# Rescheduling of the attention phase: differential-head RMS statistics moved to GpSimd, new issue-order edges around the softmaxes and weight splits, longer normalisation lag

A Trainium2 kernel in Tile, reviewed for correctness before it was run.

## The reference

~~~python
import math
import jax, jax.numpy as jnp
from jax import lax
import numpy as np
D_MODEL = 1024
BATCH = 1
SEQ = 512
DEPTH = 1
HEAD_DIM = 64
SWA_HEADS = 8
SWA_KV_HEADS = 2
SWA_GROUP = SWA_HEADS // SWA_KV_HEADS
WINDOW = 128
DIFF_HEADS = 4
DIFF_VDIM = 2 * HEAD_DIM
BLOCK = 128
D_FF = 2816
CONV_WIDTH = 3
RMS_EPS = 1e-6
NEG_INF = -1e30
SWA_Q = SWA_HEADS * HEAD_DIM
SWA_KV = SWA_KV_HEADS * HEAD_DIM
DIFF_QK = DIFF_HEADS * 2 * HEAD_DIM
DIFF_V = DIFF_HEADS * DIFF_VDIM
IN_COLS = SWA_Q + 2 * SWA_KV + 2 * DIFF_QK + DIFF_V + 2 * D_MODEL
kernel_name = "hybrid_swa_sink_diffattn_alibi_convffn_adaln"
def _rmsnorm(x, g):
    xf = x.astype(jnp.float32)
    y = xf * lax.rsqrt(jnp.mean(xf * xf, axis=-1, keepdims=True) + RMS_EPS)
    return (y * g.astype(jnp.float32)).astype(x.dtype)
def _alibi_slopes(n):
    return jnp.array([2.0 ** (-8.0 * (i + 1) / n) for i in range(n)], dtype=jnp.float32)
def _sliding_window_attention(q, k, v, sinks, slopes):
    b, s, _, d = q.shape
    nb = s // BLOCK
    qb = q.reshape(b, nb, BLOCK, SWA_KV_HEADS, SWA_GROUP, d)
    def with_prev(t):
        tb = t.reshape(b, nb, BLOCK, SWA_KV_HEADS, d)
        prev = jnp.concatenate([jnp.zeros_like(tb[:, :1]), tb[:, :-1]], axis=1)
        return jnp.concatenate([prev, tb], axis=2)
    kb, vb = with_prev(k), with_prev(v)
    scores = jnp.einsum('bnqkgd,bnskd->bnkgqs', qb, kb).astype(jnp.float32) * (d ** -0.5)
    qi = jnp.arange(BLOCK)[:, None]
    kj = jnp.arange(2 * BLOCK)[None, :]
    delta = qi + BLOCK - kj
    key_pos = jnp.arange(nb)[:, None, None] * BLOCK - BLOCK + kj[None]
    valid = (delta >= 0) & (delta < WINDOW) & (key_pos >= 0)
    bias = -slopes[:, :, None, None] * delta.astype(jnp.float32)
    scores = jnp.where(valid[None, :, None, None], scores + bias, NEG_INF)
    sink = jnp.broadcast_to(sinks.astype(jnp.float32).reshape(SWA_KV_HEADS, SWA_GROUP, 1, 1),
                            scores.shape[:-1] + (1,))
    probs = jax.nn.softmax(jnp.concatenate([scores, sink], axis=-1), axis=-1)[..., :-1]
    out = jnp.einsum('bnkgqs,bnskd->bnqkgd', probs.astype(v.dtype), vb)
    return out.reshape(b, s, SWA_HEADS * d)
def _diff_attention(q, k, v, lam, lam_init, subln_g, slopes):
    b, s = q.shape[:2]
    nb = s // BLOCK
    qb = jnp.moveaxis(q.reshape(b, nb, BLOCK, DIFF_HEADS, 2, HEAD_DIM), 1, 0)
    key_pos = jnp.arange(s)
    scale = HEAD_DIM ** -0.5
    def block_fn(args):
        qblk, n = args
        scores = jnp.einsum('bqhmd,bshmd->bhmqs', qblk, k).astype(jnp.float32) * scale
        q_pos = n * BLOCK + jnp.arange(BLOCK)
        delta = q_pos[:, None] - key_pos[None, :]
        scores = scores - slopes[:, None, None, None] * delta.astype(jnp.float32)
        scores = jnp.where(delta >= 0, scores, NEG_INF)
        p = jax.nn.softmax(scores, axis=-1)
        a = p[:, :, 0] - lam * p[:, :, 1]
        return jnp.einsum('bhqs,bshe->bqhe', a.astype(v.dtype), v)
    out = lax.map(block_fn, (qb, jnp.arange(nb)))
    out = jnp.moveaxis(out, 0, 1).reshape(b, s, DIFF_HEADS, DIFF_VDIM)
    out = _rmsnorm(out, subln_g) * (1.0 - lam_init)
    return out.reshape(b, s, DIFF_V)
def _conv_ffn(h, w_up, conv_w, conv_b, w_down):
    u = h @ w_up
    a, g = jnp.split(u, 2, axis=-1)
    s = a.shape[1]
    ap = jnp.pad(a, ((0, 0), (CONV_WIDTH - 1, 0), (0, 0)))
    a = ap[:, 0:s] * conv_w[0] + ap[:, 1:s + 1] * conv_w[1] + ap[:, 2:s + 2] * conv_w[2] + conv_b
    return (jax.nn.gelu(a, approximate=False) * g) @ w_down
def setup_inputs(seed: int = 0) -> dict:
    key = jax.random.key(seed)
    ks = jax.random.split(key, 20)
    nrm = lambda k, shape, s: jax.random.normal(k, shape, jnp.float32) * s
    D = D_MODEL
    return {
        "x": nrm(ks[0], (BATCH, SEQ, D), 1.0),
        "c": nrm(ks[1], (BATCH, D), 1.0),
        "w_ada": nrm(ks[2], (DEPTH, D, 6 * D), 0.5 * D ** -0.5),
        "b_ada": nrm(ks[3], (DEPTH, 6 * D), 0.02),
        "norm1_g": 1.0 + nrm(ks[4], (DEPTH, D), 0.02),
        "w_in": nrm(ks[5], (DEPTH, D, IN_COLS), D ** -0.5),
        "swa_sinks": nrm(ks[6], (DEPTH, SWA_HEADS), 1.0),
        "diff_lambda": nrm(ks[7], (DEPTH, 4, HEAD_DIM), 0.1),
        "diff_subln_g": 1.0 + nrm(ks[8], (DEPTH, DIFF_VDIM), 0.02),
        "w_branch_swa": nrm(ks[9], (DEPTH, SWA_Q, D), SWA_Q ** -0.5),
        "w_branch_diff": nrm(ks[10], (DEPTH, DIFF_V, D), DIFF_V ** -0.5),
        "w_out": nrm(ks[11], (DEPTH, D, D), D ** -0.5),
        "norm2_g": 1.0 + nrm(ks[12], (DEPTH, D), 0.02),
        "w_up": nrm(ks[13], (DEPTH, D, 2 * D_FF), D ** -0.5),
        "conv_w": nrm(ks[14], (DEPTH, CONV_WIDTH, D_FF), CONV_WIDTH ** -0.5),
        "conv_b": nrm(ks[15], (DEPTH, D_FF), 0.02),
        "w_down": nrm(ks[16], (DEPTH, D_FF, D), D_FF ** -0.5),
        "final_g": 1.0 + nrm(ks[17], (D,), 0.02),
    }
def reference(x, c, w_ada, b_ada, norm1_g, w_in, swa_sinks, diff_lambda, diff_subln_g,
              w_branch_swa, w_branch_diff, w_out, norm2_g, w_up, conv_w, conv_b, w_down, final_g):
    b, s, _ = x.shape
    sizes = [SWA_Q, SWA_KV, SWA_KV, DIFF_QK, DIFF_QK, DIFF_V, D_MODEL, D_MODEL]
    points = [int(p) for p in np.cumsum(sizes)[:-1]]
    slopes_swa = _alibi_slopes(SWA_HEADS).reshape(SWA_KV_HEADS, SWA_GROUP)
    slopes_diff = _alibi_slopes(DIFF_HEADS)
    cs = jax.nn.silu(c)
    for l in range(DEPTH):
        mod = cs @ w_ada[l] + b_ada[l]
        shift1, scale1, gate1, shift2, scale2, gate2 = [m[:, None, :] for m in jnp.split(mod, 6, axis=-1)]
        h = _rmsnorm(x, norm1_g[l]) * (1.0 + scale1) + shift1
        proj = h @ w_in[l]
        qa, ka, va, qd, kd, vd, ga, gd = jnp.split(proj, points, axis=-1)
        out_a = _sliding_window_attention(
            qa.reshape(b, s, SWA_HEADS, HEAD_DIM),
            ka.reshape(b, s, SWA_KV_HEADS, HEAD_DIM),
            va.reshape(b, s, SWA_KV_HEADS, HEAD_DIM),
            swa_sinks[l], slopes_swa)
        lam_init = 0.8 - 0.6 * math.exp(-0.3 * l)
        lp = diff_lambda[l].astype(jnp.float32)
        lam = jnp.exp(jnp.sum(lp[0] * lp[1])) - jnp.exp(jnp.sum(lp[2] * lp[3])) + lam_init
        out_d = _diff_attention(
            qd.reshape(b, s, DIFF_HEADS, 2, HEAD_DIM),
            kd.reshape(b, s, DIFF_HEADS, 2, HEAD_DIM),
            vd.reshape(b, s, DIFF_HEADS, DIFF_VDIM),
            lam, lam_init, diff_subln_g[l], slopes_diff)
        merged = (jax.nn.sigmoid(ga) * (out_a @ w_branch_swa[l])
                  + jax.nn.sigmoid(gd) * (out_d @ w_branch_diff[l]))
        x = x + gate1 * (merged @ w_out[l])
        h2 = _rmsnorm(x, norm2_g[l]) * (1.0 + scale2) + shift2
        x = x + gate2 * _conv_ffn(h2, w_up[l], conv_w[l], conv_b[l], w_down[l])
    return _rmsnorm(x, final_g)
_drawn_inputs = setup_inputs
def setup_inputs(seed=0):
    import zlib
    import numpy as np
    out = dict(_drawn_inputs(seed))
    spreads = {}
    factors = {'norm1_g': 8.0,
     'swa_sinks': 100.505,
     'diff_lambda': 3.973,
     'diff_subln_g': 27.309,
     'norm2_g': 8.0,
     'conv_b': 22.233,
     'final_g': 24.826}
    for name, (base, spread) in spreads.items():
        noise = np.random.default_rng([zlib.crc32(name.encode()), seed]).standard_normal(out[name].shape)
        drawn = base * np.exp(spread * noise) if base else spread * noise
        out[name] = __import__('jax').numpy.asarray(drawn.astype(out[name].dtype))
    for name, factor in factors.items():
        out[name] = (out[name] * factor).astype(out[name].dtype)
    return out
~~~

## The kernel before

This version passed the check below.

Parts that the change does not touch are left out, as marked.

~~~python
from contextlib import ExitStack
import concourse.bass as bass
import concourse.tile as tile
from concourse import mybir
from concourse.masks import make_identity
from concourse._compat import with_exitstack
F32 = mybir.dt.float32
F32R = mybir.dt.float32r
AF = mybir.ActivationFunctionType
ALU = mybir.AluOpType
PSUM = bass.MemoryType.PSUM
P = 128
D = 1024
S = 512
KT = D // P
NT = S // P
DFF = 2816
FT = DFF // P
EPS = 1e-6
NEG = -1e30
LAM_INIT = 0.2
SWA_PAIRS = 4
DIFF_HEADS = 4
WB = 3
HP = 100000
ST = 6
ADA_LATE = 180
ADA_EVERY = 5
G1_AT = 12
M5_AT = 4
STAT_LAG = (6, 6, 6, 6)
ROW_LAG = (8, 8, 8, 5)
NORM_LAG = (30, 30, 30, 24)
VA_AT = 5
SWA_FILL = (2, 1, 6, 2, 2, 2, 2, 5, 0)
DIFF_FILL = (3, 2, 4, 2)
NCOL = 161
G1COL = NCOL + 16
G2COL = NCOL + 24
TILE_QA, TILE_QD, TILE_KD, TILE_GA, TILE_GD = -2, 2, 6, 10, 18
@with_exitstack
def kernel_body(
    ctx: ExitStack,
    tc: tile.TileContext,
    x: bass.AP,
# ... lines 46 to 60 left out
):
# ... lines 62 to 64 left out
    def pool(name, bufs=1, space=None, stack=ctx):
        kw = {} if space is None else {"space": space}
        return stack.enter_context(tc.tile_pool(name=name, bufs=bufs, reuse_waits="tile", **kw))
    cpool = pool("const")
# ... lines 69 to 72 left out
    def bank(tag, bufs, shape, name, dt=F32):
        return ps.tile(shape, dt, tag=tag, bufs=bufs, name=name)
# ... lines 75 to 79 left out
        return bank("t", 2, list(shape), name)
    def vbank(name, shape=(P, S)):
        return bank("v", 1, list(shape), name)
    def raw_tile(shape, name):
        return wp.tile(shape, F32, tag="raw", bufs=4, name=name)
    def to_rows(dst, lo, n, name):
        turned = vbank(name, (P, P))
        nc.tensor.transpose(turned, cols[:, lo + n - P : lo + n], ident)
        part = cpool.tile([32, P], F32, tag="part", name=name + "p")
        with tc.high_priority(offset=HP):
            nc.scalar.copy(part, turned[96:])
        d = dp.tile([n, P], F32, name=name + "d")
        nc.gpsimd.dma_start(d, part[32 - n :])
        nc.gpsimd.dma_start(dst, d.rearrange("k q -> (k q)").partition_broadcast(P))
    casts, lows, recent = [None], [None], [None, None]
    def split_pair(raw, shape, name):
        hi = wp.tile(shape, F32R, tag="whi", bufs=WB, name=name + "_h")
        lo = wp.tile(shape, F32R, tag="wlo", bufs=WB, name=name + "_l")
        casts[0], lows[0] = split(hi, lo, raw)
        recent[:] = recent[1:] + lows
        return hi, lo
    def split(hi, lo, src):
        return nc.scalar.copy(hi, src), nc.vector.tensor_sub(lo, src, hi.bitcast(F32))
    def mm3(o, lh, ll, rh, rl, start, stop):
        nc.tensor.matmul(o, lh, rh, start=start, stop=False)
        nc.tensor.matmul(o, lh, rl, start=False, stop=False)
        nc.tensor.matmul(o, ll, rh, start=False, stop=stop)
    ident = cpool.tile([P, P], F32, name="ident")
    make_identity(nc, ident)
    ones = cpool.tile([P, P], F32, name="ones")
    nc.gpsimd.memset(ones, 1.0)
    warm = cpool.tile([P, 1], F32, name="warm")
    nc.vector.memset(warm, 0.0)
    nc.scalar.activation(warm, warm, AF.Exp)
    hold = cpool.tile([P, 1], F32, name="hold")
    mhalf = cpool.tile([P, 4], F32, name="mhalf")
    nc.gpsimd.memset(mhalf, -0.5)
    cols = cpool.tile([P, NCOL + 32], F32, name="cols")
    nc.scalar.dma_start(cols[:, :NCOL], columns)
# ... lines 119 to 121 left out
    sink = cpool.tile([P, 8], F32, name="sink")
    lamv = cpool.tile([P, 4, 64], F32, name="lamv")
    def rstd_start(ssq, n, d, wpool, plus=None):
        ms = wpool.tile([P, n], F32, tag="rs_a", bufs=3, name="ms")
        if plus is None:
            nc.vector.tensor_scalar(ms, ssq, 1.0 / d, EPS, ALU.mult, ALU.add)
        else:
            nc.vector.scalar_tensor_tensor(ms, ssq, 1.0 / d, plus, ALU.mult, ALU.add)
        r0 = wpool.tile([P, n], F32, tag="rs_c", bufs=3, name="r0")
        nc.gpsimd.tensor_tensor(r0, ms, mhalf[:, :n], ALU.pow)
        return ms, r0
    def rstd_end(dst, ms, r0, n, wpool):
        t = wpool.tile([P, n], F32, tag="rs_b", bufs=3, name="rt")
        if n == 1:
            nc.vector.scalar_tensor_tensor(t, r0, r0, ms, ALU.mult, ALU.mult)
        else:
            nc.vector.tensor_mul(t, r0, r0)
            nc.vector.tensor_mul(t, t, ms)
        nc.vector.scalar_tensor_tensor(dst, t, -3.0, r0, ALU.add, ALU.mult)
    def root_start(ssq, d, wpool, plus):
        r0 = wpool.tile([P, 1], F32, tag="rs_c", bufs=3, name="r0")
        nc.scalar.activation(r0, ssq, AF.Sqrt, bias=plus, scale=1.0 / d)
        ms = wpool.tile([P, 1], F32, tag="rs_a", bufs=3, name="ms")
        nc.vector.scalar_tensor_tensor(ms, ssq, 1.0 / d, plus, ALU.mult, ALU.add)
        return ms, r0
    def root_end(dst, ms, r0, wpool):
        nc.vector.reciprocal(r0, r0)
        rstd_end(dst, ms, r0, 1, wpool)
    def root_table(behind):
        nc.scalar.activation(warm, behind, AF.Sqrt, scale=0.0)
    def rstd_m2(dst, ssq, n, d, wpool, plus=None):
        rstd_end(dst, *rstd_start(ssq, n, d, wpool, plus), n, wpool)
    def parts_of(n):
        a = big.tile([P, 6, S], F32R, tag=f"h{n}A", name=f"hT{n}A")
        b = big.tile([P, 2, S], F32R, tag=f"h{n}B", name=f"hT{n}B")
        return [a[:, k] for k in range(6)] + [b[:, k] for k in range(2)]
    hTh, hTl = parts_of("h"), parts_of("l")
    p1 = ExitStack()
    pp = pool("p1", stack=p1)
    xT = big.tile([P, KT // 2, 2 * S], F32, tag="qa", name="xT")
    adaw, w0, wts = {}, {}, {}
    def load_ada(k):
        if k % 4 < 2:
            adaw[k] = big.tile([P, 2, D], F32, tag=("outh", "outl")[k % 4], name=f"adaw{k}")
        else:
            adaw[k] = pp.tile([P, 2, D], F32, tag="adaw", bufs=2, name=f"adaw{k}")
        for j in (1, 0):
            src = w_ada_t[(1 - j) * D + k * P : (1 - j) * D + (k + 1) * P, :] if k or j else w_ada_0
            nc.sync.dma_start(adaw[k][:, j], src)
    def load_w0(k):
# ... lines 172 to 187 left out
    FEATURES = {0: 0, 5: 1, 1: 2, 2: 3}
    TOKENS = {3: 0, 4: 1, 6: 2, 7: 3}
    man = ExitStack()
    man.enter_context(tc.manual_schedule(engines={nc.vector.engine, nc.scalar.engine, nc.tensor.engine, nc.gpsimd.engine}))
    def keep_warm(n):
        for i in range(n):
            nc.tensor.matmul(acc[5][:, :P], ones, ones, start=True, stop=True)
    qsc = cpool.tile([P, 4], F32, name="qsc")
    for i in range(4):
        nc.gpsimd.memset(qsc[0:64, i : i + 1], 2.0 ** (i - 2))
        nc.gpsimd.memset(qsc[64:128, i : i + 1], 2.0 ** (i + 2))
    dsw = cpool.tile([P, 256], F32, name="dsw")
    nc.gpsimd.iota(dsw, [[1, 256]], base=-128, channel_multiplier=-1, allow_small_or_imprecise_dtypes=True)
    nc.gpsimd.affine_select(dsw, dsw, [[-1, 256]], ALU.is_ge, NEG, base=128, channel_multiplier=1)
    nc.gpsimd.affine_select(dsw, dsw, [[1, 256]], ALU.is_gt, NEG, base=0, channel_multiplier=-1)
    ddf = cpool.tile([P, 512], F32, name="ddf")
    nc.gpsimd.iota(ddf, [[1, 512]], base=-384, channel_multiplier=-1, allow_small_or_imprecise_dtypes=True)
    nc.gpsimd.affine_select(ddf, ddf, [[-1, 512]], ALU.is_ge, NEG, base=384, channel_multiplier=1)
    eps = cpool.tile([P, 1], F32, name="eps")
    nc.gpsimd.memset(eps, EPS)
    keep_warm(10)
    cs = cpool.tile([P, 8], F32, name="cs")
# ... lines 210 to 213 left out
    csb = big.tile([P, D], F32, tag="row", name="csb")
# ... lines 215 to 222 left out
    cb = cpool.tile([P, 8], F32, name="cb")
    nc.vector.tensor_mul(cb, bsc1, n1g)
    mods = {k: pp.tile([P, 16], F32, tag="mod", bufs=3, name=f"mod{k}") for k in range(KT)}
# ... lines 226 to 232 left out
    def split_hi(k, sl=slice(0, D)):
        pl, nb = (wp, WB) if k % 2 == 0 else (pp, 2)
        if k not in wts:
            wts[k] = [pl.tile([P, D], F32R, tag=g, bufs=nb, name=f"{g}0{k}") for g in ("whi", "wlo")]
# ... lines 237 to 239 left out
    NB = P
    ALL = slice(0, S)
# ... lines 242 to 254 left out
    sqs = [pp.tile([P, 2 * S], F32, tag="sq", bufs=4, name=f"sq{p}") for p in range(KT // 2)]
    HALVES = (slice(0, S // 2), slice(S // 2, S))
# ... lines 257 to 273 left out
    r0 = pp.tile([P, NT], F32, tag="rs_c", bufs=3, name="r0")
    nc.scalar.activation(r0, stat[:, :, 0], AF.Sqrt, bias=eps, scale=1.0 / D)
    ms = pp.tile([P, NT], F32, tag="rs_a", bufs=3, name="ms")
    nc.vector.tensor_scalar(ms, stat[:, :, 0], 1.0 / D, EPS, ALU.mult, ALU.add)
    nc.vector.reciprocal(r0, r0)
    rst = pp.tile([P, NT], F32, name="rst")
# ... lines 280 to 287 left out
    rstb = pp.tile([P, S], F32, name="rstb")
# ... lines 289 to 291 left out
    def h_tile(k, which, sl=ALL):
        if k not in hfs:
            hfs[k] = pp.tile([P, S], F32, tag="hf", bufs=2, name=f"hf{k}")
# ... lines 295 to 324 left out
    h_tile(0, 1)
    nc.scalar.copy(rstb, acc[7])
    split_lo(0)
    mod_rows(1, 1)
# ... lines 329 to 349 left out
    va = big.tile([P, NT, P], F32, tag="kvB", name="va")
    man.close()
    p1.close()
    at = ExitStack()
    ap = pool("att", stack=at)
    qa = big.tile([P, 4, 2, S], F32R, tag="qa", name="qa")
    ka = big.tile([P, 2, 2, S], F32R, tag="kvA", name="ka")
    lower, upper = slice(0, 64), slice(64, P)
    outa = [big.tile([P, 4, S], F32R, tag=f"out{g}", name=f"outa{g}") for g in "hl"]
    def evac(hi, lo, src, scale=None):
        if scale is None:
            nc.scalar.copy(hi, src)
            nc.vector.tensor_sub(lo, src, hi.bitcast(F32))
        else:
            nc.scalar.activation(hi, src, AF.Copy, scale=scale)
            nc.vector.scalar_tensor_tensor(lo, src, scale, hi.bitcast(F32), ALU.mult, ALU.subtract)
    halves = ((lower, upper), (upper, lower))
    def stack(dst, src, scale, soon=HP, high=True, low=True):
        with tc.high_priority(offset=soon) if soon else ExitStack():
            sc = [scale if isinstance(scale, float) else scale[own] for own, _ in halves]
            for j in range(2) if high else ():
                own = halves[j][0]
                nc.scalar.activation(dst[own, j], src[own], AF.Copy, scale=sc[j])
            for j in range(2) if low else ():
                own, other = halves[j]
                nc.vector.scalar_tensor_tensor(
                    dst[other, j], src[own], sc[j], dst[own, j].bitcast(F32), ALU.mult, ALU.subtract
                )
    def double(dst, src, soon):
        with tc.high_priority(offset=soon):
            for j, (own, _) in enumerate(halves):
                nc.scalar.copy(dst[own, j, 0], src[own])
            for j, (own, _) in enumerate(halves):
                nc.vector.tensor_sub(dst[own, j, 1], src[own], dst[own, j, 0].bitcast(F32))
            for j, (own, other) in enumerate(halves):
                (nc.scalar.copy if j or soon == HP else nc.vector.tensor_copy)(dst[other, j], dst[own, j])
    vv = [big.tile([P, DIFF_HEADS, S], F32R, tag=f"vv{g}", name=f"vv{g}") for g in "hl"]
    vaT = big.tile([P, S], F32, tag="sq2", name="vaT")
    def keep_v(i, parts=(0, 1)):
        t = TOKENS[i] * P
        hi, lo = (v[:, :, t : t + P] for v in vv)
        src = acc[i].rearrange("p (h d) -> p h d", d=P)
        if 0 in parts:
            nc.scalar.copy(hi, src)
        if 1 in parts:
            nc.vector.tensor_sub(lo, src, hi.bitcast(F32))
    def load_tile(n, name):
        r = raw_tile([P, KT, P], name)
        nc.sync.dma_start(r, w_tiles[n])
        return split_pair(r, [P, KT, P], name)
    man = ExitStack()
    man.enter_context(tc.manual_schedule(engines={nc.vector.engine, nc.scalar.engine}))
    first_tiles = [load_tile(TILE_QA + i, f"wqa{i}") for i in (2, 3)]
    nc.scalar.copy(ka[lower, 0, 0], acc[0][lower])
    nc.scalar.copy(ka[upper, 1, 0], acc[0][upper])
    nc.vector.tensor_sub(ka[lower, 0, 1], acc[0][lower], ka[lower, 0, 0].bitcast(F32))
    nc.vector.tensor_sub(ka[upper, 1, 1], acc[0][upper], ka[upper, 1, 0].bitcast(F32))
# ... lines 407 to 410 left out
    )
    nc.scalar.copy(ka[upper, 0, 0], acc[0][lower])
    nc.scalar.copy(ka[upper, 0, 1], ka[lower, 0, 1])
    nc.scalar.activation(qa[upper, 0, 1], acc[1][upper], AF.Copy, scale=qsc[upper, 0:1])
    nc.vector.tensor_copy(ka[lower, 1, 0], acc[0][upper])
# ... lines 416 to 418 left out
    )
    stack(qa[:, 1], acc[2], qsc[:, 1:2], soon=0, low=False)
    keep_v(6, (0,))
    vat_copy = nc.scalar.copy(vaT, acc[5])
    man.close()
    keep_v(4, (0,))
    keep_v(7, (0,))
    def turn_va():
        pv = tbank("pva")
        for t in range(NT):
            nc.tensor.transpose(pv[:, t * P : (t + 1) * P], vaT[:, t * P : (t + 1) * P], ident)
        with tc.high_priority(offset=2 * HP):
            nc.scalar.copy(va.rearrange("p t d -> p (t d)"), pv)
    with tc.issue_after(tiles[KT - 1, 0].ins):
        nsink = cpool.tile([P, 8], F32, name="nsink")
        nc.vector.tensor_scalar_mul(nsink, sink, -1.0)
    man = ExitStack()
    man.enter_context(tc.manual_schedule(engines={nc.tensor.engine}))
    units, loaded, later = [], [], []
    current, tick, behind_dve = [], [0], []
    def prefetch(most=2):
        while units and len(loaded) < most:
            load, run = units.pop(0)
            loaded.append((load(), run))
    def fill(n):
        for _ in range(n):
            if not current:
# ... lines 446 to 453 left out
            if current:
                try:
                    next(current[0])
                except StopIteration:
                    current.clear()
            for e in list(later):
                e[0] -= 1
# ... lines 461 to 464 left out
            if tick[0] >= ADA_LATE and tick[0] % ADA_EVERY == 0:
                next(ada, None)
    def after(n, fn):
        later.append([n, fn])
# ... lines 469 to 476 left out
        pass
    def swa_scores(i, n0):
        if n0 == 0:
            c = pairs[i] = Pair()
            c.nm, c.lsum, c.es = (
                ap.tile([P, 2, NT], F32, tag=t, bufs=2, name=f"{t}{i}") for t in ("nm", "lsum", "es")
            )
            c.sb = [ap.tile([P, 2, P], F32, tag="st0", bufs=2, name=f"st{i}_0")]
            c.sb += [ap.tile([P, 2, 256], F32, tag="st", bufs=ST, name=f"st{i}_{n}") for n in range(1, NT)]
            c.pT = []
        c = pairs[i]
        sps = {j: sbank(f"sw{i}_{n0}_{j}", (P, 2, 256)) for j in range(2)}
        order = [(j, n) for j in range(2) for n in (n0, n0 + 1)]
        for j, n in order if i == 0 or n0 else order[::2] + order[1::2]:
            w = P if n == 0 else 2 * P
            k0 = max(0, n - 1) * P
            qs, ks = slice(n * P, (n + 1) * P), slice(k0, k0 + w)
            for b in range(2):
                nc.tensor.matmul(sps[j][:, n - n0, :w], qa[:, i, j, qs], ka[:, j, b, ks], start=b == 0, stop=b == 1)
        for j in range(2):
            for n in (n0, n0 + 1):
                w = P if n == 0 else 2 * P
                with tc.high_priority(offset=HP):
                    h = i + 4 * j
                    c.last = nc.vector.tensor_tensor_reduce(
                        c.sb[n][:, j, :w], sps[j][:, n - n0, :w], dsw[:, 256 - w : 256], -(2.0 ** -(h + 1)),
                        nsink[:, h : h + 1], ALU.add, ALU.min, c.nm[:, j, n : n + 1],
                    )
    def swa_softmax(i):
        with tc.high_priority(offset=HP):
            c = pairs[i]
            for j in range(2):
                h = i + 4 * j
                nc.scalar.activation(c.es[:, j], c.nm[:, j], AF.Exp, bias=sink[:, h : h + 1])
                for n in range(NT):
                    w = P if n == 0 else 2 * P
                    nc.scalar.activation(
                        c.sb[n][:, j, :w], c.sb[n][:, j, :w], AF.Exp, bias=c.nm[:, j, n : n + 1], scale=-1.0,
                        accum_out=c.lsum[:, j, n : n + 1],
                    )
                nc.vector.tensor_add(c.lsum[:, j], c.lsum[:, j], c.es[:, j])
                nc.vector.reciprocal(c.lsum[:, j], c.lsum[:, j])
                for n in range(NT):
                    w = P if n == 0 else 2 * P
                    c.end = nc.vector.tensor_scalar_mul(c.sb[n][:, j, :w], c.sb[n][:, j, :w], c.lsum[:, j, n : n + 1])
    def swa_transpose(i, j):
        c = pairs[i]
        pt = ap.tile([P, 1024], F32, tag=("aTh", "aTl")[j], bufs=2, name=f"pT{i}_{j}")
        for b in range(2):
            wb = 512 if b == 0 else 384
            tp = tbank(f"tp{i}_{j}_{b}")
            for m in range(wb // P):
                kb, n = 2 * b + m // 2, 2 * b + m // 2 + m % 2
                off = (kb - max(0, n - 1)) * P
                nc.tensor.transpose(tp[:, m * P : (m + 1) * P], c.sb[n][:, j, off : off + P], ident)
            with tc.high_priority(offset=2 * HP):
                c.copy = nc.scalar.copy(pt[:, b * 512 : b * 512 + wb], tp[:, :wb])
        c.pT.append(pt)
    def swa_values(i):
        o = (vbank, sbank)[i % 2](f"oa{i}")
        for kb in (0, 2, 1, 3):
            w = P if kb == 3 else 2 * P
            for j in range(2):
                hd = slice(64 * j, 64 * j + 64)
                nc.tensor.matmul(
                    o[hd, kb * P : kb * P + w], va[:, kb, hd], pairs[i].pT[j][:, kb * 256 : kb * 256 + w],
                    start=kb == 0, stop=kb == 3, skip_group_check=True,
                )
        evac(outa[0][:, i], outa[1][:, i], o)
    heads = {}
    def add_q(i):
        def q(wts):
            o = fbank(f"pqa{i}")
            yield from steps(o, wts, hT, KT)
            stack(qa[:, i], o, qsc[:, i : i + 1])
        units.append((None, q))
    def add_head(h):
        def q(wts):
            t = heads[h] = ap.tile([P, 6, S], F32R, tag="qk", bufs=2, name=f"qk{h}")
            o = fbank(f"pq{h}")
            yield from steps(o, wts, hT, KT)
            stack(t[:, 0:2], o, 2.0 ** (2 * h - 1), HP if h > 1 else HP // 2)
        def k(wts):
            t = heads[h]
            o = fbank(f"pk{h}")
            yield from steps(o, wts, hT, KT)
            double(t[:, 2:6].rearrange("p (j b) s -> p j b s", b=2), o, HP if h > 1 else HP // 2)
        for run, n in ((q, TILE_QD), (k, TILE_KD)):
            units.append((lambda n=n: load_tile(n + h, f"w{n}_{h}"), run))
    AW = 384
    def diff_scores(*ss):
# ... lines 568 to 581 left out
        for s, sps, w in ops:
            h, n = divmod(s, NT)
            mx = ap.tile([P, 2], F32, tag="dmx", bufs=3, name=f"dmx{h}_{n}")
            pm = []
            for m in range(2):
                st = ap.tile([P, w], F32, tag="st", bufs=ST, name=f"sd{h}_{n}_{m}")
                with tc.high_priority(offset=HP):
                    nc.vector.tensor_tensor_reduce(
                        st, sps[m], ddf[:, 512 - w : 512], -(2.0 ** (-2 * (h + 1))), 3e38, ALU.add, ALU.min,
# ... lines 591 to 594 left out
    def diff_softmax(s):
        with tc.high_priority(offset=HP):
            h, n = divmod(s, NT)
            mx, pm = scored[s]
            if n == 0:
                sums[h] = ap.tile([P, 2, NT], F32, tag="dls", bufs=2, name=f"dls{h}")
            l0, l1 = (sums[h][:, m, n : n + 1] for m in range(2))
            for m in range(2):
                nc.scalar.activation(
                    pm[m], pm[m], AF.Exp, bias=mx[:, m : m + 1], scale=-1.0, accum_out=(l0, l1)[m]
                )
            nc.vector.reciprocal(l1, l1)
            nc.vector.scalar_tensor_tensor(l1, l0, nlam, l1, ALU.mult, ALU.mult)
            end = nc.vector.scalar_tensor_tensor(pm[0], pm[1], l1, pm[0], ALU.mult, ALU.add)
            probs[s] = pm[0]
        return end
    def diff_transpose(s):
        h, n = divmod(s, NT)
        if n == 0:
            aTs[h] = [ap.tile([P, 1664], F32R, tag=g, bufs=2, name=f"{g}{h}") for g in ("aTh", "aTl")]
        tp = tbank(f"td{h}_{n}")
        for k in range(n + 1):
            nc.tensor.transpose(tp[:, k * P : (k + 1) * P], probs[s][:, k * P : (k + 1) * P], ident)
        hi, lo = (a.rearrange("p (b q) -> p b q", q=P)[:, n : 4 * n + 1 : 3] for a in aTs[h])
        with tc.high_priority(offset=HP):
            evac(hi, lo, tp[:, : (n + 1) * P].rearrange("p (k q) -> p k q", q=P))
    def diff_values(h):
        aTh, aTl = aTs[h]
# ... lines 623 to 630 left out
        sq = big.tile([P, S], F32, tag="sq2", name=f"sq{h}")
        of = big.tile([P, S], F32, tag=("kvA", "kvB")[h % 2], name=f"of{h}")
        nc.scalar.activation(sq, o, AF.Square)
        nc.scalar.activation(of, o, AF.Copy, scale=sublnc)
        def stats():
            pss = vbank(f"pss{h}", (P, NT))
            for n in range(NT):
                nc.tensor.matmul(pss[:, n : n + 1], sq[:, n * P : (n + 1) * P], ones[:, 0:1], start=True, stop=True)
            rs = cols[:, NCOL + NT * h : NCOL + NT * h + NT]
            l0, e0 = sums[h][:, 0], sums[h][:, 1]
            nc.vector.scalar_tensor_tensor(e0, l0, EPS, l0, ALU.mult, ALU.mult)
            with tc.high_priority(offset=HP):
                rstd_m2(rs, pss, NT, P, ap, plus=e0)
            last = h == DIFF_HEADS - 1
            rb = big.tile([P, S], F32, tag="sq2", name="rb3") if last else ap.tile([P, S], F32, tag="rb", name=f"rb{h}")
            def spread():
                with ExitStack() as place:
                    for b in recent:
                        place.enter_context(tc.issue_after(b.ins))
                    nc.vector.tensor_mul(of, of, rb)
                with tc.high_priority(offset=HP):
                    split(vv[0][:, h], vv[1][:, h], of)
            after(ROW_LAG[h], lambda: to_rows(rb, NCOL + NT * h, NT, f"rs{h}"))
            after(NORM_LAG[h], spread)
        after(STAT_LAG[h], stats)
    def ada_behind(op):
        behind_dve[:] = [op]
        next(ada)
        behind_dve.clear()
    late_mod = cpool.tile([P, 32], F32, name="late_mod")
    def ada_rows():
        for idx in range(32):
            r = raw_tile([P, D], f"ra{idx}")
            nc.sync.dma_start(r, w_ada_t[2 * D + idx * P : 2 * D + (idx + 1) * P, :])
            with ExitStack() as place:
                place.enter_context(tc.high_priority(offset=HP // 2))
                for b in behind_dve or recent:
                    place.enter_context(tc.issue_after(b.ins))
                nc.vector.tensor_tensor_reduce(r, r, csb, 1.0, 0.0, ALU.mult, ALU.add, late_mod[:, idx : idx + 1])
            yield
    pair_w = {}
    def add_gate_a(j):
        def gate(wts):
            o = fbank(f"pga{j}")
            yield from steps(o, wts, hT, KT)
            with tc.high_priority(offset=HP):
                nc.scalar.activation(ta[:, j], o, AF.Tanh, scale=0.5)
        def load():
# ... lines 679 to 693 left out
        units.append((load, branch))
    pairs, firsts, scored, probs, aTs, sums = {}, {}, {}, {}, {}, {}
    ada = ada_rows()
    for i in (2, 3):
# ... lines 698 to 700 left out
    add_head(1)
    with tc.issue_after(vat_copy.ins):
        fill(SWA_FILL[0])
        swa_scores(0, 0)
        with tc.issue_after(pairs[0].last.ins):
            fill(SWA_FILL[1])
            swa_scores(0, 2)
    with tc.issue_after(pairs[0].last.ins), tc.issue_after(vat_copy.ins):
        with tc.high_priority(offset=HP):
            keep_v(6, (1,))
            keep_v(4, (1,))
# ... lines 712 to 714 left out
        lp = cpool.tile([P, 2, 64], F32, tag="part", name="lp")
        ls = cpool.tile([P, 2], F32, name="ls")
        nlam = cpool.tile([P, 1], F32, name="nlam")
# ... lines 718 to 721 left out
        nc.vector.tensor_scalar_add(nlam, nlam, -LAM_INIT)
        fill(VA_AT)
        turn_va()
        fill(SWA_FILL[2] - VA_AT)
    for i in range(SWA_PAIRS):
        more = i + 1 < SWA_PAIRS
        if more:
            swa_scores(i + 1, 0)
        fill(SWA_FILL[3])
        swa_transpose(i, 0)
        fill(SWA_FILL[4] + i % 2)
        swa_transpose(i, 1)
        if more:
            swa_scores(i + 1, 2)
        fill(SWA_FILL[5])
        if more:
            swa_softmax(i + 1)
            ada_behind(pairs[i + 1].end)
        fill(SWA_FILL[6])
        if i % 2:
            swa_values(i - 1)
            swa_values(i)
        fill(SWA_FILL[7 + i % 2])
    while units or loaded or current:
        fill(1)
    ta = big.tile([P, KT, S], F32, tag="qa", name="ta")
    for j in range(2):
        add_gate_a(j)
    diff_scores(0, 1)
    diff_softmax(0)
    diff_softmax(1)
    with tc.issue_after(pairs[SWA_PAIRS - 1].copy.ins):
        fill(DIFF_FILL[0])
    for s in range(4 * DIFF_HEADS):
        h, n = divmod(s, NT)
        if n == 3 and h < 2:
            waiting = units[:]
            units.clear()
            add_head(h + 2)
            units.extend(waiting)
        if n == 0 and h:
            for j in ((2,), (3,), (4, 5))[h - 1]:
                add_gate_a(j)
        fill(DIFF_FILL[1])
        nxt = {0: (), 1: (s + 1,), 2: (s + 1,), 3: (s + 1, s + 2)}[n] if s < 15 else ()
        if nxt:
            diff_scores(*nxt)
        fill(DIFF_FILL[2])
        diff_transpose(s)
        for z in nxt:
            end = diff_softmax(z)
        if nxt:
            ada_behind(end)
        if n == 0 and h:
            fill(1)
            diff_values(h - 1)
            fill(DIFF_FILL[3] - 1)
    for j in range(6, KT):
        add_gate_a(j)
    fill(4)
    diff_values(DIFF_HEADS - 1)
    while units or loaded or current:
        fill(1)
    at.close()
    bp = pool("mlp")
    def gpart(i, shape, name, dt=F32):
        if i < 2:
            return big.tile(shape, dt, tag=("vvh", "vvl")[i], name=name)
        return bp.tile(shape, dt, tag=f"gT{i}", name=name)
    mg = [[bp.tile([P, 2, S], F32R, tag="gx", bufs=5, name=f"mg{i}{b}") for b in "hl"] for i in range(2)]
    mg += [[bp.tile([P, 2, S], F32R, tag="gx", bufs=5, name="mg2h"), bp.tile([P, 2, S], F32R, tag="y", name="mg2l")]]
    mg += [[bp.tile([P, 2, S], F32R, tag="fgb", name="mg3h"), gpart(5, [P, 2, S], "mg3l", F32R)]]
# ... lines 794 to 809 left out
    def add_merge(j):
        def load():
            if j % 2 == 0:
                r = raw_tile([P, 4, 2 * P], f"wbd{j}")
                nc.sync.dma_start(r, wbd[:, j * P : (j + 2) * P].rearrange("(i p) n -> p i n", p=P))
                if j % 4:
                    wb = bp.tile([P, 2, 4, 2 * P], F32R, tag="m5w", name=f"wbd{j}")
                else:
                    wb = gpart(3, [P, 2, 4, 2 * P], f"wbd{j}", F32R)
                wh, wl = wb[:, 0], wb[:, 1]
                casts[0], lows[0] = split(wh, wl, r)
                recent[:] = recent[1:] + lows
                pair_w["d"] = wh, wl
            return pair_w["d"]
        def branch(wts):
# ... lines 825 to 829 left out
            nc.vector.tensor_add(td, td, ta[:, j])
            split(mgh[j], mgl[j], td)
        units.append((load, branch))
    for j in range(KT):
# ... lines 834 to 836 left out
    add_merge(KT - 1)
    while units or loaded or current or later:
        fill(1)
    root_table(tds[KT - 1][:, 0:1])
    for _ in ada:
        fill(1)
    while later:
        fill(1)
    man.close()
    def brow(dst, src):
        nc.gpsimd.dma_start(dst, src.partition_broadcast(P))
    TAIL = 3
    xnp = [gpart(i, [P, 2, D], f"xn{i}") for i in range(2)]
# ... lines 850 to 853 left out
    g2row = big.tile([P, D], F32, tag="row", name="g2row")
    with tc.manual_schedule(engines={nc.tensor.engine}):
        to_rows(g2row, G2COL, KT, "g2")
    g2b = [g2row[:, hf * S : (hf + 1) * S] for hf in range(2)]
    x1 = big.tile([P, NT, D], F32, tag="qa", name="x1")
# ... lines 859 to 867 left out
    def load_rows(src, k, name, gate):
# ... lines 869 to 871 left out
        return split_pair(r, [P, D], name)
    def tok_proj(acc, lh, ll, wts, nk, done, half_done=None):
        def step(k, t, hfs=(0, 1)):
            wh, wl = wts[k]
# ... lines 876 to 894 left out
    bh = big.tile([P, 3, 4, 256], F32R, tag="hhA", name="bh")
    bl = big.tile([P, 3, 4, 256], F32R, tag="hlA", name="bl")
# ... lines 897 to 905 left out
    def add_and_stat(acc, dst, x, wpool, name):
        ss = []
        for hf in range(2):
            sl = slice(hf * S, (hf + 1) * S)
            nc.vector.tensor_add(dst[:, sl], x[:, sl], acc[hf])
            sq = wpool.tile([P, S], F32, tag="sq2", bufs=1, name=f"sq{name}{hf}")
            s1 = wpool.tile([P, 1], F32, tag="ss2", bufs=8, name=f"ss{name}{hf}")
# ... lines 913 to 916 left out
        rs = wpool.tile([P, 1], F32, tag="rs2", bufs=4, name=f"rs{name}")
        rstd_m2(rs, ss[1], 1, D, wpool, plus=ss[0])
        return rs
    NPR, H = FT // 2, S // 2
# ... lines 921 to 924 left out
    early_w = [
        big.tile([P, 2, 4, 256], F32R, tag=g, name=f"early{i}") for i, g in enumerate(("kvA", "kvB", "outh", "outl"))
    ]
    W, R = {}, {}
# ... lines 929 to 933 left out
    def gx4(name):
        return bp.tile([P, 4, 256], F32, tag="gx", bufs=5, name=name)
# ... lines 936 to 943 left out
    SRC = dict(p1="a11", m5="s1", m6="s1", p2="a12", m7="s3", p3="s1", p4="a22")
# ... lines 945 to 947 left out
    def cast_w(J, name):
        W[J, name] = [
            wp.tile([P, 4, 256], F32R, tag=g, bufs=WB, name=f"{name}_{J}_{g}") for g in ("whi", "wlo")
        ]
        nc.scalar.copy(W[J, name][0], R[J, SRC[name]])
    def low_w(J, name):
        hi, lo = W[J, name]
        nc.vector.tensor_sub(lo, R[J, SRC[name]], hi.bitcast(F32))
    def prep(J, name, dst=None):
        if dst is not None:
            W[J, name] = dst
# ... lines 959 to 978 left out
    m5w = bp.tile([P, 2, 4, 256], F32R, tag="m5w", name="m5w")
# ... lines 980 to 983 left out
    tt = [
        big.tile([P, 2, 4, 256], F32R, tag=g, name=f"t{i + 1}") for i, g in enumerate(("kvA", "kvB", "outh", "outl"))
    ]
    b11, b21 = (big.tile([P, 4, 256], F32, tag=f"h{g}B", name=f"braw{n}") for g, n in (("h", "11"), ("l", "21")))
# ... lines 988 to 991 left out
    T = dict(
# ... lines 993 to 1030 left out
    def behind(J, name):
        o = [] if name == "c22" else psum(J, name)
        g2 = g22[:, J % 2] if name in ("m5", "m7", "c22") else None
        if name == "p1":
            av[J] = big.tile([P, 2, S], F32, tag=("hhB", "hlB")[J % 2], name=f"a{J}")
# ... lines 1036 to 1071 left out
    def square2(t, hfs=(0, 1)):
        for hf in hfs:
            sq = big.tile([P, S], F32, tag="sq2", name=f"sqo{t}{hf}")
            ssq[t, hf] = bp.tile([P, 1], F32, tag="ss2", bufs=8, name=f"sso{t}{hf}")
# ... lines 1076 to 1080 left out
    def norm_b(t):
        rs = bp.tile([P, 1], F32, tag="rs2", bufs=4, name=f"rso{t}")
        root_end(rs, *r2[t], bp)
        xns[t] = xnp[t // 2][:, t % 2]
        return rs
    def norm_c(t, rs):
        nc.vector.tensor_scalar_mul(xns[t], x1[:, t], rs)
    def norm_halves(t, rs):
        nc.vector.tensor_scalar_mul(xns[t][:, :S], x1[:, t, :S], rs)
        nc.scalar.activation(xns[t][:, S:], x1[:, t, S:], AF.Copy, scale=rs)
    def turn2(t, g):
# ... lines 1092 to 1097 left out
        return tp
    def mod_one(dst, tp, g, kk, on_vector=False):
        k = 2 * g + kk
        if on_vector:
# ... lines 1102 to 1202 left out
    fgb = bp.tile([P, D], F32, tag="fgb", name="fgbr")
    pairs2 = bp.tile([P, 2 * S], F32, tag="y", name="pairs2")
# ... lines 1205 to 1352 left out
    cbuf = [big.tile([P, 2048], F32, tag=g, name=f"chain_{g}") for g in ("kvA", "kvB", "outh", "outl")]
# ... lines 1354 to 1357 left out
    s2 = big.tile([P, NPR, H], F32, tag="hhA", name="s2")
    s4 = big.tile([P, NPR, H], F32, tag="hlA", name="s4")
    second = {g: big.tile([P, 2, S], F32, tag=t, name=f"b22_{g}") for g, t in enumerate(("hhB", "hlB"))}
# ... lines 1361 to 1400 left out
    def square(t, hf):
        sq = big.tile([P, S], F32, tag="sq2", name=f"sqd{t}{hf}")
        s1 = bp.tile([P, 1], F32, tag="ss2", bufs=8, name=f"ssd{t}{hf}")
# ... lines 1404 to 1409 left out
    def stat_end(t):
        rs = bp.tile([P, 1], F32, tag="rs2", bufs=4, name=f"rsd{t}")
# ... lines 1412 to 1417 left out
    def after_pass(name):
        V = nc.vector
# ... lines 1420 to 1478 left out
    def last_square(u, sl=slice(0, S)):
        sq = big.tile([P, S], F32, tag="sq2", name=f"sqe{u}_{sl.start}")
        s1 = bp.tile([P, 1], F32, tag="ss2", bufs=8, name=f"sse{u}_{sl.start}")
        nc.scalar.activation(sq[:, sl], res(2 + u, 0)[:, sl], AF.Square, accum_out=s1)
        return s1
    def partial(s1, plus=EPS):
        nc.vector.tensor_scalar(s1, s1, 1.0 / D, plus, ALU.mult, ALU.add)
        return s1
    def last_final(u, rs):
        nc.vector.scalar_tensor_tensor(res(2 + u, 0), res(2 + u, 0), rs, fgb[:, :S], ALU.mult, ALU.mult)
        nc.sync.dma_start(od[(2 + u) * P : (3 + u) * P, :S], res(2 + u, 0))
    def last_scale2(u, rs, q):
        nc.scalar.activation(res(2 + u, 1), e2[:, u], AF.Copy, scale=rs)
        q.dma_start(od[(2 + u) * P : (3 + u) * P, S:], res(2 + u, 1))
    def last_rows(todo):
# ... lines 1494 to 1511 left out
        rs0 = bp.tile([P, 1], F32, tag="rs2", bufs=4, name="rse0")
# ... lines 1513 to 1521 left out
        rs1 = bp.tile([P, 1], F32, tag="rs2", bufs=4, name="rse1")
# ... lines 1523 to 1527 left out
    def prepare(i, g):
# ... lines 1529 to 1531 left out
        wh = wp.tile([P, n, S], F32R, tag="whi", bufs=WB, name=f"{name}wh{g}")
        wl = wp.tile([P, n, S], F32R, tag="wlo", bufs=WB, name=f"{name}wl{g}")
        ax = bp.tile([P, 2, n, H], F32R, tag="gx", bufs=5, name=f"{name}a{g}")
# ... lines 1535 to 1541 left out
        ops[i, g] = ah, al, wh, wl
    def multiply(i, g, u, sl=slice(0, S), o=None, fresh=False):
        name, bank2 = passes[i][:2]
        ah, al, wh, wl = ops[i, g]
# ... lines 1546 to 1555 left out
    NG = len(grp)
    HOLD = 3
    EACH = {3: (0, 2, 2, 2, 1, 1), 4: (0, 0, 1, 1, 2, 2), 5: (0, 0, 2, 2, 2, 2), 6: (0, 0, 2, 2, 3, 3)}
# ... lines 1559 to 1577 left out
_INS = [
# ... lines 1579 to 1581 left out
_OUTS = [((1, 512, 1024), "float32")]
def kernel(**inputs):
# ... lines 1584 to 1605 left out
    for name in _INS:
        a = _np.ascontiguousarray(laid[name])
        arrays[f"in_{name}_dram"] = a
        args.append(nc.dram_tensor(f"in_{name}_dram", a.shape, mybir.dt.from_np(a.dtype), kind="ExternalInput").ap())
    for i, (shape, dtype) in enumerate(_OUTS):
        dt = mybir.dt.from_np(_np.dtype(dtype))
        args.append(nc.dram_tensor(f"out_{i}_dram", shape, dt, kind="ExternalOutput").ap())
# ... lines 1613 to 1617 left out
~~~

## The change

The change takes small arithmetic off VectorE while the differential attention runs. The per-head rstd chain in `stats` goes to GpSimd, and `spread` is traced later to cover the longer chain. Weight low-part splits are ordered behind the latest differential softmax, and each sliding-window softmax behind the previous pair's first transpose copy, so that critical work issues first. Priorities, copy engines and fill positions are retuned to match.

~~~diff
--- before.py
+++ after.py
@@ -29,9 +29,9 @@
 G1_AT = 12
 M5_AT = 4
 STAT_LAG = (6, 6, 6, 6)
 ROW_LAG = (8, 8, 8, 5)
-NORM_LAG = (30, 30, 30, 24)
+NORM_LAG = (38, 38, 38, 24)
 VA_AT = 5
 SWA_FILL = (2, 1, 6, 2, 2, 2, 2, 5, 0)
 DIFF_FILL = (3, 2, 4, 2)
 NCOL = 161
@@ -85,18 +85,19 @@
     def to_rows(dst, lo, n, name):
         turned = vbank(name, (P, P))
         nc.tensor.transpose(turned, cols[:, lo + n - P : lo + n], ident)
         part = cpool.tile([32, P], F32, tag="part", name=name + "p")
-        with tc.high_priority(offset=HP):
+        with tc.high_priority(offset=2 * HP):
             nc.scalar.copy(part, turned[96:])
         d = dp.tile([n, P], F32, name=name + "d")
         nc.gpsimd.dma_start(d, part[32 - n :])
         nc.gpsimd.dma_start(dst, d.rearrange("k q -> (k q)").partition_broadcast(P))
-    casts, lows, recent = [None], [None], [None, None]
+    casts, lows, recent, ends = [None], [None], [None, None], []
     def split_pair(raw, shape, name):
         hi = wp.tile(shape, F32R, tag="whi", bufs=WB, name=name + "_h")
         lo = wp.tile(shape, F32R, tag="wlo", bufs=WB, name=name + "_l")
-        casts[0], lows[0] = split(hi, lo, raw)
+        with tc.issue_after(ends[0].ins) if ends else ExitStack():
+            casts[0], lows[0] = split(hi, lo, raw)
         recent[:] = recent[1:] + lows
         return hi, lo
     def split(hi, lo, src):
         return nc.scalar.copy(hi, src), nc.vector.tensor_sub(lo, src, hi.bitcast(F32))
@@ -381,9 +382,9 @@
                 nc.scalar.copy(dst[own, j, 0], src[own])
             for j, (own, _) in enumerate(halves):
                 nc.vector.tensor_sub(dst[own, j, 1], src[own], dst[own, j, 0].bitcast(F32))
             for j, (own, other) in enumerate(halves):
-                (nc.scalar.copy if j or soon == HP else nc.vector.tensor_copy)(dst[other, j], dst[own, j])
+                (nc.scalar.copy if soon == HP else nc.vector.tensor_copy)(dst[other, j], dst[own, j])
     vv = [big.tile([P, DIFF_HEADS, S], F32R, tag=f"vv{g}", name=f"vv{g}") for g in "hl"]
     vaT = big.tile([P, S], F32, tag="sq2", name="vaT")
     def keep_v(i, parts=(0, 1)):
         t = TOKENS[i] * P
@@ -482,9 +483,9 @@
                 ap.tile([P, 2, NT], F32, tag=t, bufs=2, name=f"{t}{i}") for t in ("nm", "lsum", "es")
             )
             c.sb = [ap.tile([P, 2, P], F32, tag="st0", bufs=2, name=f"st{i}_0")]
             c.sb += [ap.tile([P, 2, 256], F32, tag="st", bufs=ST, name=f"st{i}_{n}") for n in range(1, NT)]
-            c.pT = []
+            c.pT, c.copies = [], [None, None]
         c = pairs[i]
         sps = {j: sbank(f"sw{i}_{n0}_{j}", (P, 2, 256)) for j in range(2)}
         order = [(j, n) for j in range(2) for n in (n0, n0 + 1)]
         for j, n in order if i == 0 or n0 else order[::2] + order[1::2]:
@@ -502,10 +503,12 @@
                         c.sb[n][:, j, :w], sps[j][:, n - n0, :w], dsw[:, 256 - w : 256], -(2.0 ** -(h + 1)),
                         nsink[:, h : h + 1], ALU.add, ALU.min, c.nm[:, j, n : n + 1],
                     )
     def swa_softmax(i):
-        with tc.high_priority(offset=HP):
+        with tc.high_priority(offset=HP), ExitStack() as place:
             c = pairs[i]
+            if i:
+                place.enter_context(tc.issue_after(pairs[i - 1].copies[0].ins))
             for j in range(2):
                 h = i + 4 * j
                 nc.scalar.activation(c.es[:, j], c.nm[:, j], AF.Exp, bias=sink[:, h : h + 1])
                 for n in range(NT):
@@ -529,9 +532,9 @@
                 kb, n = 2 * b + m // 2, 2 * b + m // 2 + m % 2
                 off = (kb - max(0, n - 1)) * P
                 nc.tensor.transpose(tp[:, m * P : (m + 1) * P], c.sb[n][:, j, off : off + P], ident)
             with tc.high_priority(offset=2 * HP):
-                c.copy = nc.scalar.copy(pt[:, b * 512 : b * 512 + wb], tp[:, :wb])
+                c.copy = c.copies[j] = nc.scalar.copy(pt[:, b * 512 : b * 512 + wb], tp[:, :wb])
         c.pT.append(pt)
     def swa_values(i):
         o = (vbank, sbank)[i % 2](f"oa{i}")
         for kb in (0, 2, 1, 3):
@@ -637,11 +640,17 @@
             for n in range(NT):
                 nc.tensor.matmul(pss[:, n : n + 1], sq[:, n * P : (n + 1) * P], ones[:, 0:1], start=True, stop=True)
             rs = cols[:, NCOL + NT * h : NCOL + NT * h + NT]
             l0, e0 = sums[h][:, 0], sums[h][:, 1]
-            nc.vector.scalar_tensor_tensor(e0, l0, EPS, l0, ALU.mult, ALU.mult)
+            nc.gpsimd.tensor_tensor(e0, l0, l0, ALU.mult)
+            nc.gpsimd.tensor_scalar_mul(e0, e0, EPS)
             with tc.high_priority(offset=HP):
-                rstd_m2(rs, pss, NT, P, ap, plus=e0)
+                ms, r0 = rstd_start(pss, NT, P, ap, plus=e0)
+                t = ap.tile([P, NT], F32, tag="rs_b", bufs=3, name="rt")
+                nc.gpsimd.tensor_tensor(t, r0, r0, ALU.mult)
+                nc.gpsimd.tensor_tensor(t, t, ms, ALU.mult)
+                nc.gpsimd.tensor_scalar_add(t, t, -3.0)
+                nc.gpsimd.tensor_tensor(rs, t, r0, ALU.mult)
             last = h == DIFF_HEADS - 1
             rb = big.tile([P, S], F32, tag="sq2", name="rb3") if last else ap.tile([P, S], F32, tag="rb", name=f"rb{h}")
             def spread():
                 with ExitStack() as place:
@@ -768,15 +777,15 @@
             diff_scores(*nxt)
         fill(DIFF_FILL[2])
         diff_transpose(s)
         for z in nxt:
-            end = diff_softmax(z)
+            ends[:] = [diff_softmax(z)]
         if nxt:
-            ada_behind(end)
+            ada_behind(ends[0])
         if n == 0 and h:
-            fill(1)
+            fill(DIFF_FILL[3])
             diff_values(h - 1)
-            fill(DIFF_FILL[3] - 1)
+    ends.clear()
     for j in range(6, KT):
         add_gate_a(j)
     fill(4)
     diff_values(DIFF_HEADS - 1)
~~~

## The check

The check is the build for the chip, then a run in the instruction-level simulator with its race detector on. The run must end, and the outputs must be finite and agree with the reference within bounds. The ways it can end:

A. it passes
B. a data race: two accesses to the same memory (SBUF, PSUM or DRAM) that nothing orders, a PSUM bank conflict among them
C. a semaphore race: a wait that different increments can meet, or an increment or clear that is not ordered with a wait and can change what the wait sees
D. deadlock or hang: instructions wait on each other for ever, whether the build finds the cycle, the simulator stops, or the run times out
E. NaN or inf turns up in an output or on the way
F. wrong values: finite, but they differ from the reference by more than the check allows
G. a read of memory that was never written or still holds another tile's data, or an access out of bounds
H. the build refuses the kernel: no space, an operand or instruction that the hardware rules do not allow, or a check of the builder such as low-precision accumulation
I. the chip stops the program with an error

## The review, before the run

**GpSimd statistics.** The only PSUM operand, `pss`, is still read by VectorE inside `rstd_start`. Every new GpSimd operand (`l0`, `e0`, `r0`, `ms`, `t`, `rs`) lives in SBUF, so the Trainium skill's PSUM page, which bars GpSimd from PSUM, is respected. The formula is unchanged: `t = r0*r0*ms`, then `t-3`, then times `r0`. `EPS*l0*l0` only changes its rounding order. `scalar_tensor_tensor` is split into plain `tensor_tensor` and `tensor_scalar` forms. The `rs_a`, `rs_b` and `rs_c` tags keep 3 slots. Tile orders `rs` in `cols` before the transpose in `to_rows`. Safe.

**`sums` reuse.** Tag `dls` has 2 slots. `stats(h)` is traced 6 ticks after `diff_values(h)`, in iteration s=4h+5. `sums[h+2]` is first written in s=4h+7. Safe.

**`double`.** For `soon == HP` nothing changes. Otherwise j=1 also uses `nc.vector.tensor_copy` between 64-partition halves. The old j=0 copy and `nc.vector.tensor_copy(ka[lower, 1, 0], acc[0][upper])` already have that form. Safe.

**`issue_after` edges.** `copies[0]` of pair i is set by `swa_transpose(i, 0)` before `swa_softmax(i + 1)` is traced, and i=0 is skipped. `ends[0]` is a VectorE instruction, so only the `tensor_sub` in `split_pair` gains an edge, and it points to an earlier traced softmax. That softmax depends on scores traced before the split. `ends.clear()` follows the loop, so the tail is unaffected. No cycle arises from these edges alone.

**Fill position.** `fill(2); diff_values` replaces `fill(1); diff_values; fill(1)`. The distance between successive `diff_values` calls in the loop stays 3*6+8 = 26 ticks.

**`of` slots.** `of{h}` and `of{h+2}` share kvA or kvB. `spread(h)` now lands 6+38 = 44 ticks after `diff_values(h)`, and `diff_values(h+2)` comes at 52 for h=0 and at 48 for h=1. The order holds.

**`rb` slot.** Tag `rb` has one slot. `to_rows(h+1)` is traced at 26+6+8 = 40 ticks, now before `spread(h)` at 44; before the change, `spread(h)` came at 36. The later DMA must therefore wait for a release that is traced after it. Nothing `spread(h)` needs depends on that DMA: the `v` bank is freed by the copy into `part`, and `part` by the DMA into `d`. This is a delay, not a cycle.

**Least trusted place: `spread(2)` against `at.close()`.** `rb2` belongs to the `att` pool; only `rb3` is put in `big`.
- Assume 8 ticks per gate, q or k unit and 4 per branch unit. The `steps` body is not shown.
- Counting from the start of the differential phase, `diff_values(2)` is at tick 87, `stats(2)` at 93 and `spread(2)` at 131.
- Work totals 4*8 + 8*12 = 128 ticks plus one idle tick, so the drain loop ends and the pool closes near 129.
- Before the change, `spread(2)` stood at 122, inside the pool's life.

On this count `rb2` is read about two ticks after its pool closes. The builder could refuse that. If an `mlp` tile takes its bytes, a wait cycle is also possible: the `wbd0` split may be in `recent`, which `spread` must follow, while its high part waits for `rb2` to be released. Against this, releases depend on all accessors, the overlap is not certain, and one or two extra ticks per unit would remove the problem. The shown lines do not settle it.

**Other numerics.** `vv[...][:, 2]` must be normalised before the merge branch reads it. `spread(2)` still precedes `spread(3)`, whose timing relative to the merge does not change. Safe.

**Priority.** `2 * HP` on the `part` copy only reorders ready ScalarE work.

Chances: A 0.51, B 0.03, C 0.01, D 0.19, E 0.02, F 0.03, G 0.06, H 0.14, I 0.01.

Forecast: A

## The result

The version deadlocked.

~~~text
DeadlockException: Deadlock detected!
Tile x1_2833 (needed by I-2834, InstDMACopy from kernel.py::869) is waiting for a slot of tag 'qa' of pool 'big' (bufs=1); all of that tag's slots are held by ta_1225.
Tile ra18_2442 (needed by I-2443, InstDMACopy from kernel.py::673) is waiting for a slot of tag 'raw' of pool 'w' (bufs=4); all of that tag's slots are held by ra15_2368, ra16_2387, ra17_2422, wbd0_2350.
If the tiles on a line above must be live at the same time, raise bufs= for their tag or give some of them another tag.
  line 1622, in kernel: with tile.TileContext(nc) as tc:
~~~

## The repair

A later version passed the same check. Against the failing version:

~~~diff
--- before.py
+++ after.py
@@ -24,19 +24,19 @@
 WB = 3
 HP = 100000
 ST = 6
 ADA_LATE = 180
 ADA_EVERY = 5
 G1_AT = 12
 M5_AT = 4
 STAT_LAG = (6, 6, 6, 6)
 ROW_LAG = (8, 8, 8, 5)
-NORM_LAG = (38, 38, 38, 24)
+NORM_LAG = (34, 34, 34, 24)
 VA_AT = 5
 SWA_FILL = (2, 1, 6, 2, 2, 2, 2, 5, 0)
 DIFF_FILL = (3, 2, 4, 2)
 NCOL = 161
 G1COL = NCOL + 16
 G2COL = NCOL + 24
 TILE_QA, TILE_QD, TILE_KD, TILE_GA, TILE_GD = -2, 2, 6, 10, 18
 @with_exitstack
 def kernel_body(
@@ -85,24 +85,23 @@
     def to_rows(dst, lo, n, name):
         turned = vbank(name, (P, P))
         nc.tensor.transpose(turned, cols[:, lo + n - P : lo + n], ident)
         part = cpool.tile([32, P], F32, tag="part", name=name + "p")
         with tc.high_priority(offset=2 * HP):
             nc.scalar.copy(part, turned[96:])
         d = dp.tile([n, P], F32, name=name + "d")
         nc.gpsimd.dma_start(d, part[32 - n :])
         nc.gpsimd.dma_start(dst, d.rearrange("k q -> (k q)").partition_broadcast(P))
-    casts, lows, recent, ends = [None], [None], [None, None], []
+    casts, lows, recent = [None], [None], [None, None]
     def split_pair(raw, shape, name):
         hi = wp.tile(shape, F32R, tag="whi", bufs=WB, name=name + "_h")
         lo = wp.tile(shape, F32R, tag="wlo", bufs=WB, name=name + "_l")
-        with tc.issue_after(ends[0].ins) if ends else ExitStack():
-            casts[0], lows[0] = split(hi, lo, raw)
+        casts[0], lows[0] = split(hi, lo, raw)
         recent[:] = recent[1:] + lows
         return hi, lo
     def split(hi, lo, src):
         return nc.scalar.copy(hi, src), nc.vector.tensor_sub(lo, src, hi.bitcast(F32))
     def mm3(o, lh, ll, rh, rl, start, stop):
         nc.tensor.matmul(o, lh, rh, start=start, stop=False)
         nc.tensor.matmul(o, lh, rl, start=False, stop=False)
         nc.tensor.matmul(o, ll, rh, start=False, stop=stop)
     ident = cpool.tile([P, P], F32, name="ident")
@@ -377,19 +376,19 @@
                     dst[other, j], src[own], sc[j], dst[own, j].bitcast(F32), ALU.mult, ALU.subtract
                 )
     def double(dst, src, soon):
         with tc.high_priority(offset=soon):
             for j, (own, _) in enumerate(halves):
                 nc.scalar.copy(dst[own, j, 0], src[own])
             for j, (own, _) in enumerate(halves):
                 nc.vector.tensor_sub(dst[own, j, 1], src[own], dst[own, j, 0].bitcast(F32))
             for j, (own, other) in enumerate(halves):
-                (nc.scalar.copy if soon == HP else nc.vector.tensor_copy)(dst[other, j], dst[own, j])
+                (nc.scalar.copy if j or soon == HP else nc.vector.tensor_copy)(dst[other, j], dst[own, j])
     vv = [big.tile([P, DIFF_HEADS, S], F32R, tag=f"vv{g}", name=f"vv{g}") for g in "hl"]
     vaT = big.tile([P, S], F32, tag="sq2", name="vaT")
     def keep_v(i, parts=(0, 1)):
         t = TOKENS[i] * P
         hi, lo = (v[:, :, t : t + P] for v in vv)
         src = acc[i].rearrange("p (h d) -> p h d", d=P)
         if 0 in parts:
             nc.scalar.copy(hi, src)
         if 1 in parts:
@@ -693,19 +692,22 @@
                         wba[256 * a : 256 * a + 256, j * P : (j + 2) * P].rearrange("(i p) n -> p i n", p=64),
                     )
                 pair_w["a"] = split_pair(r, [P, 4, 2 * P], f"wba{j}")
             return pair_w["a"]
         def branch(wts):
             o = fbank(f"pA{j}")
             rhs = [[outa[b][:, k] for k in range(4)] for b in range(2)]
             yield from steps(o, wts, rhs, 4, cl=slice(j % 2 * P, j % 2 * P + P))
             nc.vector.scalar_tensor_tensor(ta[:, j], ta[:, j], 1.0, o, ALU.add, ALU.mult)
-        units.append((lambda: load_tile(TILE_GA + j, f"wga{j}"), gate))
+        def load_gate():
+            with ExitStack() if j else tc.high_priority(offset=HP):
+                return load_tile(TILE_GA + j, f"wga{j}")
+        units.append((load_gate, gate))
         units.append((load, branch))
     pairs, firsts, scored, probs, aTs, sums = {}, {}, {}, {}, {}, {}
     ada = ada_rows()
     for i in (2, 3):
         add_q(i)
         loaded.append((first_tiles[i - 2], units.pop()[1]))
     add_head(0)
     add_head(1)
     with tc.issue_after(vat_copy.ins):
@@ -769,28 +771,27 @@
             add_head(h + 2)
             units.extend(waiting)
         if n == 0 and h:
             for j in ((2,), (3,), (4, 5))[h - 1]:
                 add_gate_a(j)
         fill(DIFF_FILL[1])
         nxt = {0: (), 1: (s + 1,), 2: (s + 1,), 3: (s + 1, s + 2)}[n] if s < 15 else ()
         if nxt:
             diff_scores(*nxt)
-        fill(DIFF_FILL[2])
+        fill(DIFF_FILL[2] + (n == 0))
         diff_transpose(s)
         for z in nxt:
-            ends[:] = [diff_softmax(z)]
+            end = diff_softmax(z)
         if nxt:
-            ada_behind(ends[0])
+            ada_behind(end)
         if n == 0 and h:
             fill(DIFF_FILL[3])
             diff_values(h - 1)
-    ends.clear()
     for j in range(6, KT):
         add_gate_a(j)
     fill(4)
     diff_values(DIFF_HEADS - 1)
     while units or loaded or current:
         fill(1)
     at.close()
     bp = pool("mlp")
     def gpart(i, shape, name, dt=F32):
~~~

## Which parts matter

Each of these was run through the same check:

- only the part of the repair at lines 33 to 33 (from `NORM_LAG = (38, 38, 38, 24)`) of the failing version: passed the check
- only the part of the repair at lines 98 to 99 (from `with tc.issue_after(ends[0].ins) if ends else ExitStack():`) of the failing version: deadlocked, as before
- only the part of the repair at lines 386 to 386 (from `(nc.scalar.copy if soon == HP else nc.vector.tensor_copy)(dst[other, j`) of the failing version: deadlocked, as before
- only the part of the repair at lines 702 to 702 (from `units.append((lambda: load_tile(TILE_GA + j, f"wga{j}"), gate))`) of the failing version: deadlocked, as before
- only the part of the repair at lines 778 to 787 (from `fill(DIFF_FILL[2])`) of the failing version: deadlocked, as before

## Why

**Cause.** The line is `NORM_LAG = (38, 38, 38, 24)`. It moves the tracing of `spread(0)`, `spread(1)` and `spread(2)`. For head 2, by the count below, it moves the read of `rb2` past `at.close()`, and `rb2` is a tile of the `att` pool.

**Arithmetic.** Count ticks from the differential phase, with 8 per gate, q or k unit and 4 per branch. The body of `steps` is left out, so these unit lengths are assumed.
- `diff_values(2)` falls at 87, `stats(2)` at 93 and `spread(2)` at 93 + 38 = 131.
- The work is 4*8 + 8*12 = 128 ticks. One tick is idle, just before gates 6 and 7 are added, so the pool closes near 129.

**The cycle, in code order.** After the close, `bp = pool("mlp")` opens. `add_merge(0)` loads `wbd0` and splits it into `gpart(3, [P, 2, 4, 2 * P], f"wbd{j}", F32R)`, which is an `mlp` tile. That split puts its `tensor_sub` into `recent`. On this count `spread(2)` is traced later; the lines that queue the merges are partly left out.
- The earlier instruction, the `wbd0` split, needs bytes that `att` had. On this reading they include `rb2`'s, which are released only after `nc.vector.tensor_mul(of, of, rb)` of `spread(2)`.
- That later multiply is placed behind every entry of `recent` by `issue_after`, and so behind the `wbd0` split. Each waits for the other.

**The message.** It lists the consequences.
- The raw tile `wbd0_2350` is never split, so it keeps a `raw` slot.
- `ra15`, `ra16` and `ra17` have higher tile numbers. Their reduces follow `behind_dve or recent`; they are stuck behind the low split and hold the other three slots. `ra18`, later still, waits for one of the four to be freed.
- `ta` is held because the merges never finish. `x1`, later in the code, waits for `ta`.

**The repair.** `NORM_LAG` at 34 alone passed. `spread(2)` then falls at 127, before the close. It can follow only weight splits of the earlier phase, and `rb2` is read before any `mlp` tile asks for its bytes. The cycle is removed rather than hidden, though by this count the margin is two ticks.

The other four parts, each tried alone, still deadlocked. The `issue_after(ends[0].ins)` edge, the copy engine in `double` and the priority in `load_gate` are therefore no cure, and the lag-only run passed with the failing form of all of them in place. `fill(DIFF_FILL[2] + (n == 0))` moves both sides. With lag 38 it puts `spread(2)` at 135 and, through extra idle ticks, the close at 133, so it still fails. With lag 34 it gives 131 against 133. The count agrees with every run shown that moves these ticks.

**Not settled.** The tool names neither `rb2` nor the `mlp` tile, so the overlap of bytes is inferred. Lag 34 also brings `spread(h)` back to the tick of `to_rows(h+1)`, both at 40, which bears on the single `rb` slot. The runs do not separate the two effects. The message does favour the first: no tile waits for tag `rb`, and the lowest-numbered stuck raw tile it names is `wbd0`, which is traced after the close. Moving `rb2` into a pool that outlives `att`, as `rb3` is, would test this (not run).

## On a chip

Nothing reaches a chip: the exception is raised at `with tile.TileContext(nc) as tc:`, so no program is produced. On the reading above, the objection is still to a real circle in the order the code asks for, not to a rule of the checker alone. This rests on the tool message and the code.

## The review in hindsight

The review named this cause and the very cycle: "the `wbd0` split may be in `recent`, which `spread` must follow, while its high part waits for `rb2` to be released." It also had the ticks, 131 against 129. It still chose A.

The step that went wrong is "Against this, releases depend on all accessors, the overlap is not certain, and one or two extra ticks per unit would remove the problem." The first clause argues the other way: because a release waits for all accessors, the late multiply is exactly what keeps `rb2`'s bytes. The last clause set a guess about a hidden body against the review's own count.

The shown code offered a check. `rb3` alone is placed in `big`, by `if last else ap.tile(...)`. The same count puts `spread(3)` at 115 + 24 = 139, after the close, and every earlier `spread` of the passing version before it. So the code already kept the one late reader's tile out of `att`, and the new lag made a second late reader without moving its tile.

The verdict that the single `rb` slot is "a delay, not a cycle" fits the message, which lists no wait for that tag.

## What to carry to other kernels

When a change delays the tracing of deferred work, compute its new position against the close of every pool whose tiles it reads. A read traced after the close can hold bytes that an earlier traced instruction of the next pool needs. If the delayed work is also ordered behind recent instructions, as with `issue_after` on a rolling list, check whether that list now holds the very instruction that waits for those bytes.
